# A change to a kernel

A Trainium2 kernel in raw Bass. Each change is traced through the code before it is run; then its result is given, and at the end why.

## The inputs

From the reference program:

~~~python
D_MODEL = 1024
BATCH = 1
SEQ = 512
DEPTH = 1
EPS = 1e-6
POOL_WINDOWS = (2, 4, 8, 16)
POOL_GROUPS = 4
POOL_WIDTH = D_MODEL // 2
POOL_GROUP_DIM = POOL_WIDTH // POOL_GROUPS
DN_HEADS = 8
DN_HEAD_DIM = 128
DN_WIDTH = DN_HEADS * DN_HEAD_DIM
CONV_WIDTH = 4
CHUNK = 64
PEER_HEADS = 8
N_KEYS = 128
N_EXPERTS = N_KEYS * N_KEYS
PEER_TOPK = 16
PEER_HALF = 128
PEER_QUERY_DIM = 2 * PEER_HALF
PEER_BLOCK = 64
SPLIT_POINTS = (
    POOL_WIDTH,
    POOL_WIDTH + 3 * DN_WIDTH,
    POOL_WIDTH + 4 * DN_WIDTH,
    POOL_WIDTH + 4 * DN_WIDTH + DN_HEADS,
    POOL_WIDTH + 4 * DN_WIDTH + 2 * DN_HEADS,
    POOL_WIDTH + 4 * DN_WIDTH + 2 * DN_HEADS + D_MODEL,
)
IN_COLS = POOL_WIDTH + 4 * DN_WIDTH + 2 * DN_HEADS + 2 * D_MODEL
HEAD_DIM = 64
NSA_HEADS = 8
NSA_KV_HEADS = 2
SWA_HEADS = 8
SWA_KV_HEADS = 2
CMP_BLOCK = 32
CMP_STRIDE = 16
CMP_HIDDEN = 256
SLC_BLOCK = 64
N_SELECT = 16
NSA_WINDOW = 512
SWA_WINDOW = 128
Q_BLOCK = 128
RMS_EPS = 1e-6
NEG = -1e30
def setup_inputs(seed=0):
    out = dict(first_inputs(seed))
    for name, value in second_inputs(seed + 1).items():
        if name != "x":
            out[name + "_2"] = value
    return out
def setup_inputs(seed=0):
    import zlib
    import numpy as np
    out = dict(_drawn_inputs(seed))
    spreads = {}
    factors = {'b_ada_2': 4.03, 'g_post_2': 2.67, 'pe_cmp_k_2': 64.0, 'pe_cmp_v_2': 8.0}
    for name, (base, spread) in spreads.items():
        noise = np.random.default_rng([zlib.crc32(name.encode()), seed]).standard_normal(out[name].shape)
        drawn = base * np.exp(spread * noise) if base else spread * noise
        out[name] = __import__('jax').numpy.asarray(drawn.astype(out[name].dtype))
    for name, factor in factors.items():
        out[name] = (out[name] * factor).astype(out[name].dtype)
    return out
~~~

## The kernel

This version passes the check below. Parts that the changes do not touch are left out, as marked.

~~~python
import numpy as np
import concourse.bass as bass
from concourse import mybir
from contextlib import ExitStack
D = 1024
S = 512
P = 128
KT = D // P
TT = S // P
HEADS = 8
HD = 128
TOPK = 16
# ... lines 13 to 17 left out
ND = 384
# ... lines 19 to 22 left out
AHEAD = 32
# ... lines 24 to 28 left out
LEVELS = 7
# ... lines 30 to 53 left out
class Steps:
    def __init__(self, sem, first, names):
        self.sem, self.at = sem, {}
        for name in first:
            self.at[0, name] = len(self.at) + 1
        for rnd in range(HEADS // 2):
            for name in names:
                if name[0] != "+":
                    self.at[rnd, name] = len(self.at) + 1
                elif rnd < HEADS // 2 - 1:
                    self.at[rnd + 1, name[1:]] = len(self.at) + 1
    def done(self, rnd, name):
        return self.at[rnd, name]
def program(nc, x_in, stream, params_in, consts_in, keys_in, out):
# ... lines 68 to 77 left out
    with ExitStack() as ctx:
        def sb(name, cols, dt=f32):
            return ctx.enter_context(nc.sbuf_tensor(name, [P, cols], dt))
        def sem(name):
            return ctx.enter_context(nc.semaphore(name))
# ... lines 83 to 91 left out
        work = sb("work", 31600)
        ps = ctx.enter_context(nc.psum_tensor("ps", [P, 8, 512], f32))
        def const(name):
            a, w = CONST[name]
            return consts[:, a:a + w]
# ... lines 97 to 99 left out
        ident, ones, upper, iota = (const(n) for n in ("ident", "ones", "upper", "iota"))
        ADA_PART, ADA_BANK = (0, 32, 64), 4
        def view(base, at, *dims):
            n = int(np.prod(dims))
            assert at + n <= base.shape[1], (at, dims)
            v = base[:, at:at + n]
            if len(dims) == 1:
                return v
            names = "abcde"[:len(dims)]
            return v.rearrange(f"p ({' '.join(names)}) -> p {' '.join(names)}", **dict(zip(names, dims)))
        def over(ap, axis, n):
            v = ap.unsqueeze(axis)
            shape = list(v.shape)
            shape[axis] = n
            return v.broadcast_to(shape)
        XT = view(acts, 0, KT, S)
        XN = view(acts, KT * S, KT, S)
        class Region:
            def __init__(self, base, at=0):
                self.base, self.at = base, at
            def take(self, *dims):
                v = view(self.base, self.at, *dims)
# ... lines 122 to 134 left out
        r1 = Region(work)
# ... lines 136 to 138 left out
        pool_tmp = Region(work, SIDE - 2 * (16 + S)).take(2, 16 + S)
        RAW, CONV = r1.take(2, 3 + S), r1.take(2, S)
        class Slot:
            def __init__(self, region):
                t = region.take
                self.sq, self.ed, self.et, self.df = t(2, S), t(TT, HD), t(TT, HD), t(TT, HD)
                self.lk, self.t, self.tt, self.vb = t(TT, HD), t(TT, HD), t(TT, HD), t(TT, HD)
                self.kt, self.state, self.r, self.vn = t(TT, HD), t(HD), t(HD), t(HD)
# ... lines 147 to 156 stand in the diff
        QP = r2.take(4, S)
        PICK_AT = r2.at
        keys = r2.take(16, P)
        SC, SC2, CAND2 = r2.take(2, TT, P), r2.take(TT, P), r2.take(TT, 128)
        V1, I1 = r2.take(TT, 16, TOPK), r2.take(TT, 16, TOPK)
        BITS = r2.take(4, 512)
# ... lines 163 to 174 left out
        VE = view(acts, GE_AT + 2 * S, 2, S)
        I1T, I2T, GTT = TR.take(LD), TR.take(LD), TR.take(LD)
        def split_at(name, base, at, *dims):
            t = nc.alloc_sbuf_tensor_at(name, [P, int(np.prod(dims))], mybir.dt.float32r, offset=base + 4 * at)
            return view(t, 0, *dims)
        XH, XL = split_at("x_hi", work_at, 0, KT, S), split_at("x_lo", work_at, 4096, KT, S)
        DH, RING_LO = split_at("down_hi", work_at, 28672, 2, 1024), split_at("ring_lo", ring_at, 0, RING, 1024)
        r3 = Region(work, 8192)
# ... lines 183 to 188 left out
        UH, KEEP = split_at("up_hi", work_at, 8192, 4, 1024), view(work, 12288, (EXPERTS_A - KEPT) // 2, TU, 2, P)
        WH, WL = split_at("act_hi", work_at, 16384, 4, LD), split_at("act_lo", work_at, 16384 + 4 * LD, 4, LD)
        HD_IN = view(work, 18432, 2, GROUP // 2, TU, 2, P)
        GG = view(work, 26624, 2, CD, RING, BLOCK_T)
        ROW = view(work, 20480, ROWS, 1024)
        YTOK = (view(work, 25600, 1024), view(work, 6144, 1024))
        Y_BACK = view(work, 4096, TU, 1024)
# ... lines 196 to 198 left out
        SEL_L, TILE_L, TILE_Q = view(PF_FLAT, 0, 2, 2 * P), view(PF_FLAT, 4 * P, 2 * P), view(PF_FLAT, 6 * P, 2 * P).bitcast(u32)
        I1F_FLAT = I1F.rearrange("p c n j -> p (c n j)")
        LOOK_T, COL_L, COL_V, COL_W = view(I1F_FLAT, 0, 2 * P), *(view(I1F_FLAT, 2 * P + x, 1) for x in range(3))
# ... lines 202 to 211 left out
        r5 = Region(work)
# ... lines 213 to 215 left out
        SQ1 = view(work, 0, KT, S)
# ... lines 217 to 219 left out
        Q_TURNED = view(work, r5.at + KT * S + 2048, 2, S)
        X_HI2, W_HI2 = split_at("xn_hi_2", work_at, r5.at, KT, S), split_at("w_hi_2", work_at, r5.at + KT * S, 2, 1024)
        assert r5.at + KT * S + 3072 <= 31600
        r6 = Region(work, 16 * S)
        KK = r6.take(5, S)
        r6 = Region(work, 30 * S)
        XC, CB, HID = r6.take(2, 2, S), r6.take(2, 16, 62), r6.take(2, 2, 62)
        GT2 = view(work, 16 * S, 16, S)
# ... lines 228 to 254 left out
        V_STEPS = ["vb", "gu", "bkk", "diff", "l", "ltm", "tt", "t"]
        V_STEPS += ["at"]
        for l in range(1, LEVELS):
            T_STEPS += [f"x{l}"] + [f"tr{l - 1}"] * (l > 1) + [f"tx{l}"]
            A_STEPS += [f"x{l}"] + [f"tt{l - 1}"] * (l > 1)
            V_STEPS += [f"u{l}"]
        T_ENDS, A_ENDS = [[], []], [[], []]
        for c in range(TT):
            V_STEPS += [f"r{c}"] * (c > 0) + [f"s{c}"] * (c < TT - 1) + [f"o{c}"]
            for p in range(2):
                T_ENDS[p] += [f"pq{c}"] * (c > 0) + [f"v{c}", f"os{c}"] + ["+sumsq"] * (c == p + 1)
                A_ENDS[p] += [f"vn{c}"] + ["+sq"] * (c == p)
# ... lines 267 to 273 stand in the diff
            "sc_done", "sc_ready", "topk_done", "cand_ready"))
        cand_used, picked, ident_half = sem("cand_used"), sem("picked"), sem("ident_half_ready")
        gd_ready, ge_ready, gate_ready = sem("gd_ready"), sem("ge_ready"), sem("gate_ready")
        turned, turned_read = sem("turned"), sem("turned_read")
        onehot_a, onehot_b, gated_a = sem("onehot_a"), sem("onehot_b"), sem("gated_a")
        ada_rows, ada_turned = sem("ada_rows"), sem("ada_turned")
# ... lines 280 to 307 left out
        UNITS = [(kind, 2 * t + side) for t in range(4) for kind in ("cmp", "slc", "win") for side in range(2)] + [("swa", h) for h in range(8)]
# ... lines 309 to 355 left out
        def pair_side(v, level, side):
            return v.rearrange("p (a s n) -> p a s n", s=2, n=2 ** level)[:, :, side, :]
# ... lines 358 to 367 left out
        block = ctx.enter_context(nc.Block())
        @block.sync
        def _(sp):
            for q in range(4):
                sp.dma_start(view(acts, q * 2 * S, 2 * S), x_in[:, q * 2 * S:(q + 1) * 2 * S]).then_inc(x_part[q], 16)
# ... lines 373 to 503 left out
        @block.gpsimd
        def _(pool):
            g_ = nc.gpsimd
# ... lines 507 to 513 left out
            first = const("first").rearrange("p (g n) -> p g n", g=4)
            for g in range(4):
                pool.wait_ge(bank_free[g], 1)
                src = XA[:, g, :]
                for x in range(g + 1):
                    dst = pool_tmp[:, x % 2, :]
                    link(g_.tensor_tensor(dst[:, 16:], src[:, 16:], src[:, 16 - 2 ** x:16 + S - 2 ** x], ALU.add))
                    src = dst
                link(g_.tensor_tensor(RS16, src[:, 16:32], first[:, g, :], ALU.mult))
                link(g_.tensor_tensor(RS16, RS16, XA[:, g, 16:32], ALU.subtract))
                link(g_.tensor_scalar(src[:, 16:], src[:, 16:], 1.0 / 2 ** (g + 1), None, ALU.mult))
                link(g_.tensor_tensor(XA[:, g, 16:], src[:, 16:], XA[:, g, 16:], ALU.subtract))
                link(g_.tensor_copy(XA[:, g, 16:32], RS16))
            g_.memset(RS16, 0.0).then_inc(pool_ready, 1)
            def add_squares(sq, ready, before, done):
                for k in range(1, KT - 1):
                    pool.wait_ge(ready, before + k + 1)
                    last = g_.tensor_tensor(sq[:, k, :], sq[:, k, :], sq[:, k - 1, :], ALU.add)
# ... lines 532 to 535 left out
            for r in range(HEADS // 2):
                def each(fn, steps=1):
                    for p in range(2):
                        if own[p]:
                            pool.wait_ge(dG[p].sem, own[p])
                        fn(p, 2 * r + p, slots[p])
                        own[p] += steps
                def mask(p, h, s):
                    pool.wait_ge(dA[p].sem, dA[p].done(r, "sq"))
                    if r:
                        pool.wait_ge(dT[p].sem, dT[p].done(r - 1, "turn_o"))
                    g_.tensor_tensor(s.lk, over(const("strict"), 1, TT), over(beta[:, :, h], 2, P), ALU.mult)\
                        .then_inc(dG[p].sem, 1)
                def kdec(p, h, s):
# ... lines 550 to 564 stand in the diff
            for d in range(KT):
                pool.wait_ge(bank_free[d % 4], (60 + d) // 4 + 1)
                g_.tensor_tensor(XN[:, d, :], GT[:, d, :], GT[:, 8 + d, :], ALU.add).then_inc(merged, 1)
            add_squares(SQ1, norm_sq, SQ_FFN, norm_acc)
            for h in range(8):
                pool.wait_ge(topk_done, 2 * h + 2)
# ... lines 571 to 573 left out
                g_.tensor_tensor(CAND[:, :, 0:64].rearrange("p c (a b) -> p c a b", a=4),
                                 over(a[:, :, 0:4], 3, 16), over(b, 2, 4), ALU.add)
                g_.tensor_tensor(CAND[:, :, 64:112].rearrange("p c (a b) -> p c a b", a=12),
                                 over(a[:, :, 4:16], 3, 4), over(b[:, :, 0:4], 2, 12), ALU.add).then_inc(cand_ready, 1)
# ... lines 578 to 648 left out
            for d in range(KT):
                pool.wait_ge(bank_free[(121 + d) % 4], (121 + d) // 4 + 1)
                g_.tensor_tensor(XN[:, d, :], GT2[:, d, :], GT2[:, 8 + d, :], ALU.add).then_inc(merged, 1)
# ... lines 652 to 654 left out
            g_.tensor_tensor(XT[:, 1, :], XT[:, 1, :], ZZ[:, 1, :], ALU.add).then_inc(pool_out, 1)
            pool.wait_ge(dup_done, 64)
        @block.scalar
        def _(act):
# ... lines 659 to 680 left out
            def root(n, bank, eps):
                act.wait_ge(norm_sum, n)
                nc.scalar.activation(rtok, ps[:, bank, 0:TT], ACT.Sqrt, bias=eps).then_inc(rs_out, 1)
# ... lines 684 to 763 left out
            for r in range(HEADS // 2):
                def each(fn, steps=1):
                    for p in range(2):
                        if own[p]:
                            act.wait_ge(dA[p].sem, own[p])
                        fn(p, 2 * r + p, slots[p], 4 * p)
                        own[p] += steps
                def four(v):
                    return v.rearrange("p c t -> p (c t)")
                def sq(p, rnd):
                    h, s = 2 * rnd + p, slots[p]
                    if own[p]:
                        act.wait_ge(dA[p].sem, own[p])
                    nc.scalar.activation(s.sq[:, 0, :], QKV[:, h, :], ACT.Square)
                    nc.scalar.activation(s.sq[:, 1, :], QKV[:, 8 + h, :], ACT.Square).then_inc(dA[p].sem, 1)
                    own[p] += 1
                def root_qk(p, rnd):
                    act.wait_ge(dT[p].sem, dT[p].done(rnd, "sumsq"))
                    nc.scalar.activation(slots[p].rqk[:, rnd % 2, :], ps[:, 4 * p + 2, 0:8], ACT.Sqrt, bias=const("eps")[:, 0:1])\
                        .then_inc(dA[p].sem, 1)
                    own[p] += 1
                if r == 0:
                    for p in range(2):
                        sq(p, 0)
                    for p in range(2):
                        root_qk(p, 0)
                def ktok(p, h, s, b):
                    act.wait_ge(dT[p].sem, dT[p].done(r, "turn"))
                    nc.scalar.activation(four(s.kt), ps[:, b, :], ACT.Copy).then_inc(dA[p].sem, 1)
                def e(p, h, s, b):
                    act.wait_ge(dV[p].sem, dV[p].done(r, "diff"))
                    nc.scalar.activation(s.ed, s.ed, ACT.Exp, scale=-1.0)
                    nc.scalar.activation(s.et, s.et, ACT.Exp).then_inc(dA[p].sem, 1)
                    gl = ps[:, b, :].rearrange("p (c t) -> p c t", c=TT)[:, :, P - 1]
                    nc.scalar.activation(s.egl, gl, ACT.Exp)
                    nc.scalar.activation(s.edl, s.df[:, :, P - 1], ACT.Exp).then_inc(dA[p].sem, 1)
                def lts(p, h, s, b):
                    act.wait_ge(dV[p].sem, dV[p].done(r, "ltm"))
                    nc.scalar.activation(four(s.df), ps[:, b + 2, :], ACT.Copy).then_inc(dA[p].sem, 1)
                each(ktok)
                nc.scalar.activation(zero_exp[:, 6:7], eps_norm, ACT.Exp)
                if r:
                    z_high(r - 1)
                each(e, 2)
                each(lts)
# ... lines 809 to 818 stand in the diff
                def osq(c):
                    for p, s in enumerate(slots):
                        act.wait_ge(dV[p].sem, dV[p].done(r, f"o{c}"))
                        nc.scalar.activation(s.ed[:, c, :], s.t[:, c, :], ACT.Square, accum_out=s.oss[:, c:c + 1])
                more = r < HEADS // 2 - 1
                for c in range(TT):
                    def vn(p, h, s, b):
                        act.wait_ge(dT[p].sem, dT[p].done(r, f"v{c}"))
                        nc.scalar.activation(s.vn, ps[:, b + 1, 0:P], ACT.Copy).then_inc(dA[p].sem, 1)
                    each(vn)
                    if c < 2 and more:
                        sq(c, r + 1)
# ... lines 831 to 838 left out
                def oroot(p, h, s, b):
                    act.wait_ge(dV[p].sem, dV[p].done(r, f"o{TT - 1}"))
                    link(nc.scalar.activation(s.ed[:, TT - 1, :], s.t[:, TT - 1, :], ACT.Square,
                                              accum_out=s.oss[:, TT - 1:TT]))
                    nc.scalar.activation(s.ors, s.oss, ACT.Sqrt, scale=1.0 / HD, bias=const("eps")[:, 0:1])\
                        .then_inc(dA[p].sem, 1)
# ... lines 845 to 848 left out
            act.dma_start(view(acts, 0, KT * S), x_in).then_inc(x_loaded, 16)
# ... lines 850 to 1180 left out
        def _(dve):
# ... lines 1182 to 1195 left out
            def hid_low(t):
                n = nd + t
                dve.wait_ge(tile_hi, SPLIT_BEFORE[nd] + t + 1)
                v.tensor_tensor(RING_LO[:, n % RING, :], ring[:, n % RING, :], hid_tile(t).bitcast(f32),
                                ALU.subtract).then_inc(tile_lo, 1)
            def tile_low(n0, t, hi, i=None, own=None):
# ... lines 1202 to 1204 left out
                v.tensor_tensor(RING_LO[:, n % RING, :], ring[:, n % RING, :], h.bitcast(f32),
                                ALU.subtract).then_inc(tile_lo, 1)
            def x_low(j, k, src, hi, lo):
                dve.wait_ge(xn_hi, 8 * j + k + 1)
                v.tensor_tensor(lo[:, k, :], src[:, k, :], hi[:, k, :].bitcast(f32), ALU.subtract).then_inc(xn_lo, 1)
# ... lines 1210 to 1236 left out
            v.tensor_tensor(BA_LO, param("w_ba"), BA_HI.bitcast(f32), ALU.subtract).then_inc(ba_lo, 1)
# ... lines 1238 to 1259 left out
            for g in range(4):
                dve.wait_ge(yt_ready, g + 1)
                v.scalar_tensor_tensor(XA_LO[:, g, :], ps[:, 4 + g, :], param("pool_scale")[:, g:g + 1],
                                       XA_HI[:, g, :].bitcast(f32), ALU.mult, ALU.subtract).then_inc(ba_lo, 1)
# ... lines 1264 to 1271 left out
            link(v.tensor_tensor(a_in, logits[:, :, 8:16], over(param("dt_bias"), 1, TT), ALU.add))
# ... lines 1273 to 1276 left out
            v.scalar_tensor_tensor(g_log, sp_b, -1.0, over(ea, 1, TT), ALU.mult, ALU.mult).then_inc(ba_v, 1)
# ... lines 1278 to 1291 left out
            for r in range(HEADS // 2):
                def each(fn, steps=1):
                    for p in range(2):
                        if own[p]:
                            dve.wait_ge(dV[p].sem, own[p])
                        fn(p, 2 * r + p, slots[p], 4 * p)
                        own[p] += steps
                def bank(b):
                    return ps[:, b, :].rearrange("p (c t) -> p c t", c=TT)
                def rd(rnd):
                    for p, s in enumerate(slots):
                        f = s.rqk[:, rnd % 2, :]
                        dve.wait_ge(dA[p].sem, dA[p].done(rnd, "root"))
                        link(v.reciprocal(f, f))
                        v.tensor_tensor(s.sq[:, 1, :].rearrange("p (c t) -> p c t", c=TT), over(ident, 1, TT),
                                        over(f[:, TT:2 * TT], 2, P), ALU.mult).then_inc(dV[p].sem, 1)
                        own[p] += 1
                def norm_qk(rnd):
                    for p, s in enumerate(slots):
                        h, f = 8 + 2 * rnd + p, s.rqk[:, rnd % 2, 0:TT]
                        dve.wait_ge(dT[p].sem, dT[p].done(rnd, "spread"))
                        v.tensor_tensor(QKV[:, h, :], QKV[:, h, :], ps[:, 4 * p + 1, :], ALU.mult).then_inc(dV[p].sem, 1)
# ... lines 1314 to 1319 stand in the diff
                def vb(p, h, s, b):
                    dve.wait_ge(dT[p].sem, dT[p].done(r, "turn"))
                    v.tensor_tensor(s.vb, bank(b + 1), over(beta[:, :, h], 2, HD), ALU.mult).then_inc(dV[p].sem, 1)
                    v.tensor_tensor(s.gu, over(upper, 1, TT), over(g_log[:, :, h], 2, P), ALU.mult)\
                        .then_inc(dV[p].sem, 1)
                def bkk(p, h, s, b):
                    dve.wait_ge(dT[p].sem, dT[p].done(r, "gram"))
                    dve.wait_ge(dG[p].sem, dG[p].done(r, "mask"))
                    v.tensor_tensor(s.lk, bank(b + 2), s.lk, ALU.mult).then_inc(dV[p].sem, 1)
                def diff(p, h, s, b):
                    dve.wait_ge(dT[p].sem, dT[p].done(r, "decay"))
                    link(v.tensor_tensor(s.df, bank(b), over(gc[:, :, h], 2, P), ALU.subtract))
                    v.tensor_scalar(s.ed, s.df, 0.0, None, ALU.max)
                    v.scalar_tensor_tensor(s.et, s.df, 0.0, over(NOT_YET, 1, TT), ALU.min, ALU.add).then_inc(dV[p].sem, 1)
                def lower(p, h, s, b):
                    dve.wait_ge(dA[p].sem, dA[p].done(r, "e"))
                    v.tensor_tensor(s.ed, s.ed, s.lk, ALU.mult).then_inc(dV[p].sem, 1)
                def upper_kq(p, h, s, b):
                    dve.wait_ge(dT[p].sem, dT[p].done(r, "kq"))
# ... lines 1339 to 1350 stand in the diff
                    if r and fn is upper_kq:
                        z_low(r - 1)
                for l in range(1, LEVELS):
# ... lines 1354 to 1367 stand in the diff
                for c in range(TT):
                    def r_(p, h, s, b):
                        dve.wait_ge(dT[p].sem, dT[p].done(r, f"pq{c}"))
                        v.scalar_tensor_tensor(s.r, ps[:, b, 0:P], nbeg[:, c, h:h + 1], s.vb[:, c, :],
                                               ALU.mult, ALU.add).then_inc(dV[p].sem, 1)
                    def so(p, h, s, b):
                        dve.wait_ge(dT[p].sem, dT[p].done(r, f"os{c}"))
# ... lines 1375 to 1389 left out
                def dg(p, h, s, b):
                    dve.wait_ge(dA[p].sem, dA[p].done(r, "oroot"))
                    link(v.reciprocal(s.ors, s.ors))
                    v.tensor_tensor(s.lk, over(ident, 1, TT), over(s.ors, 2, P), ALU.mult).then_inc(dV[p].sem, 1)
                def fin(p, h, s, b):
                    dve.wait_ge(dT[p].sem, dT[p].done(r, "turn_o"))
# ... lines 1396 to 1420 left out
            def query_low(t):
                n = nq + t
                dve.wait_ge(tile_hi, SPLIT_BEFORE[nq] + t + 1)
                v.tensor_tensor(RING_LO[:, n % RING, :], ring[:, n % RING, :], query_tile(t).bitcast(f32),
                                ALU.subtract).then_inc(tile_lo, 1)
            def raw_low(d):
                dve.wait_ge(x_hi, d + 1)
                v.scalar_tensor_tensor(RAW_LO[:, d, :], XT[:, d, :], w_ffn[:, d:d + 1], RAW_HI[:, d, :].bitcast(f32),
                                       ALU.mult, ALU.subtract).then_inc(x_lo, 1)
# ... lines 1430 to 1458 left out
            def look_low(t):
                dve.wait_ge(look_hi, t + 1)
                hi = SH[:, t // GROUP % 2, t % GROUP, :]
                v.tensor_tensor(SL[:, t // GROUP % 2, t % GROUP, :], ring[:, (LOOK0 + t) % RING, :], hi.bitcast(f32),
                                ALU.subtract).then_inc(look_lo, 1)
# ... lines 1464 to 1500 left out
            v.tensor_copy(IDENT_H, ident).then_inc(ident_half, 1)
# ... lines 1502 to 1517 left out
            for z in range(2):
                rank = PF[:, z, :, :, :].rearrange("p c h k -> p (c h) k")
                idx = I1F.rearrange("p c (h z) j -> p (c h) z j", z=2)[:, :, z, :]
                for j in range(TOPK):
                    v.scalar_tensor_tensor(PICK[z][:, j, :].rearrange("p (n k) -> p n k", k=TOPK), rank, float(j),
                                           over(idx[:, :, j], 2, TOPK), ALU.is_equal, ALU.mult).then_inc(picked, 1)
# ... lines 1524 to 1528 left out
            v.tensor_tensor(TOP, TOP, over(GSUM, 3, TOPK), ALU.mult).then_inc(gate_ready, 1)
# ... lines 1530 to 1619 left out
            def low_act(b, i=None):
                dve.wait_ge(w_hi, nth((b + 1, 8), i))
                halves = [w[:, b % 4, :].rearrange("p (c t) -> p c t", c=TU) for w in (WL, WH)]
                v.tensor_tensor(halves[0], acts_of(b), halves[1].bitcast(f32),
                                ALU.subtract).then_inc(w_done, 1)
# ... lines 1625 to 1647 left out
            v.tensor_tensor(SHIFT[:, :, 1], mod[:, 0:KT], SHIFT[:, :, 0].bitcast(f32), ALU.subtract).then_inc(shift, 1)
            def sum_low(d):
                dve.wait_ge(x_hi, 2 * KT + d + 1)
                v.scalar_tensor_tensor(SUM_LO[:, d, :], XT[:, d, :], w_mid[:, d:d + 1], SUM_HI[:, d, :].bitcast(f32),
                                       ALU.mult, ALU.subtract).then_inc(x_lo, 1)
# ... lines 1653 to 1678 left out
            for k in range(KT + 1):
# ... lines 1680 to 1686 left out
                if k:
                    dve.wait_ge(xn_hi, 8 * X_IN2 + k)
                    v.scalar_tensor_tensor(X_LO[:, k - 1, :], XN[:, k - 1, :], mod[:, k - 1:k],
                                           X_HI2[:, k - 1, :].bitcast(f32), ALU.add, ALU.subtract).then_inc(xn_lo, 1)
            def fill_low(t):
                n = in2_seq(t)
                dve.wait_ge(tile_hi, SPLIT_BEFORE[n0] + t + 1)
                v.tensor_tensor(RING_LO[:, n % RING, :], ring[:, n % RING, :], W_HI2[:, t % 2, :].bitcast(f32),
                                ALU.subtract).then_inc(tile_lo, 1)
# ... lines 1696 to 1719 left out
            def scale(u):
# ... lines 1721 to 1726 left out
                for i in range(TT):
# ... lines 1728 to 1734 left out
                    bank, c0 = score_at(kind, i)
# ... lines 1736 to 1769 left out
            def out_low(t):
                n = no + t
                dve.wait_ge(tile_hi, SPLIT_BEFORE[no] + t + 1)
                v.tensor_tensor(RING_LO[:, n % RING, :], ring[:, n % RING, :], out_tile(t).bitcast(f32),
                                ALU.subtract).then_inc(tile_lo, 1)
# ... lines 1775 to 1822 left out
        def _(pe):
            def mm(o, lhsT, rhs, start=True, stop=True):
                return nc.tensor.matmul(o, lhsT, rhs, start=start, stop=stop, skip_group_check=True)
# ... lines 1826 to 1878 left out
            def sum_squares(sq, all_but_last, n, ready, squares, bank=SUM_BANK):
# ... lines 1880 to 1882 left out
                sum_tokens(sq, KT - 1, bank, False, True).then_inc(norm_sum, 1)
            def spread_rstd(n, bank=SUM_BANK):
                pe.wait_ge(norm_diag, n)
                mm(ps[:, bank, :], ones, RS[:, :]).then_inc(norm_bc, 1)
# ... lines 1887 to 1900 left out
            for g in range(4):
                mm(ps[:, 4 + g, :], param("pool_w")[:, g * P:(g + 1) * P], XA[:, g, 16:]).then_inc(pooly_done, 1)
            pe.wait_ge(ba_lo, 2)
            for k in range(KT):
                ks = slice(k * 16, (k + 1) * 16)
                last = three(ps[0:16, 4, :], BA_HI[:, ks], BA_LO[:, ks], X_HI1[:, k, :], X_LO[:, k, :], k == 0, k == KT - 1)
            last.then_inc(ba_done, 1)
            def pool_up(u):
                n, m = STREAM["pool_up"] + u, 52 + 2 * u
                pe.wait_ge(tile_lo, SPLIT_BEFORE[0] + n + 1)
                for o in range(2):
                    pe.wait_ge(bank_free[(m + o) % 4], (m + o) // 4)
                    for k in range(4):
                        pe.wait_ge(ba_lo, k + 2)
                        ks = slice(o * 512 + k * P, o * 512 + (k + 1) * P)
# ... lines 1916 to 1920 left out
            for c in range(TT):
                last = nc.tensor.transpose(ps[:, 5, c * 16:(c + 1) * 16], BA_ROWS[:, c * P:(c + 1) * P], ident[0:16, 0:16])
# ... lines 1923 to 1926 left out
            mm(ps[:, 6, 0:TT * 8], upper, g_log.rearrange("p c h -> p (c h)")).then_inc(gc_done, 1)
# ... lines 1928 to 1930 left out
            def fill(n):
                for x in range(filled[0], filled[0] + n):
# ... lines 1933 to 1937 left out
                    last = mm(ps[p0:p0 + 1, 3 + 4 * (j // 4), (j % 4) * P:(j % 4 + 1) * P], param("c")[:, k:k + 1],
# ... lines 1939 to 1944 left out
            for r in range(HEADS // 2):
                def each(fn):
                    for p in range(2):
                        fn(p, 2 * r + p, slots[p], 4 * p)
                def sumsq(p, rnd):
                    pe.wait_ge(dA[p].sem, dA[p].done(rnd, "sq"))
                    for x in range(8):
                        last = mm(ps[:, 4 * p + 2, x:x + 1], slots[p].sq[:, x // 4, (x % 4) * P:(x % 4 + 1) * P], ones[:, 0:1])
                    last.then_inc(dT[p].sem, 1)
                def spread(rnd):
                    for p, s in enumerate(slots):
                        pe.wait_ge(dV[p].sem, dV[p].done(rnd, "rd"))
                        mm(ps[:, 4 * p + 1, :], ones, s.sq[:, 1, :]).then_inc(dT[p].sem, 1)
                if r == 0:
                    for p in range(2):
                        sumsq(p, 0)
                    spread(0)
                def four(bank, lhsT, rhs=None):
                    for c in range(TT):
# ... lines 1964 to 1969 stand in the diff
                    four(b + 1, lambda c: QKV[:, 16 + h, c * P:(c + 1) * P])\
                        .then_inc(dT[p].sem, 1)
                    if r:
                        pe.wait_ge(dV[p].sem, dV[p].done(r - 1, "fin"))
                    four(b + 2, lambda c: QKV[:, 8 + h, c * P:(c + 1) * P], lambda c: QKV[:, 8 + h, c * P:(c + 1) * P])\
                        .then_inc(dT[p].sem, 1)
                def kq(p, h, s, b):
                    pe.wait_ge(dV[p].sem, dV[p].done(r, "vb"))
                    four(b + 1, lambda c: QKV[:, 8 + h, c * P:(c + 1) * P], lambda c: QKV[:, h, c * P:(c + 1) * P])\
                        .then_inc(dT[p].sem, 1)
                def decay(p, h, s, b):
                    pe.wait_ge(dV[p].sem, dV[p].done(r, "gu"))
                    pe.wait_ge(dA[p].sem, dA[p].done(r, "ktok"))
# ... lines 1983 to 1993 stand in the diff
                    fill(n)
                    lt(p, 2 * r + p, slots[p], 4 * p)
                for p, n in ((0, 6), (1, 6)):
                    fill(n)
# ... lines 1998 to 2017 stand in the diff
                for c in range(TT):
                    def pq(p, h, s, b):
                        pe.wait_ge(dV[p].sem, dV[p].done(r, f"o{c - 1}"))
                        mm(ps[:, b, 0:P], QKV[:, 8 + h, c * P:(c + 1) * P], s.state)
                        mm(ps[:, b, P:2 * P], QKV[:, h, c * P:(c + 1) * P], s.state).then_inc(dT[p].sem, 1)
                    def vnew(p, h, s, b):
                        pe.wait_ge(dV[p].sem, dV[p].done(r, f"r{c}" if c else f"u{LEVELS - 1}"))
                        mm(ps[:, b + 1, 0:P], s.tt[:, c, :], s.r if c else s.vb[:, 0, :]).then_inc(dT[p].sem, 1)
                    def outs(p, h, s, b):
                        pe.wait_ge(dA[p].sem, dA[p].done(r, f"vn{c}"))
                        pe.wait_ge(dG[p].sem, dG[p].done(r, "kdec"))
                        last = mm(ps[:, b + 1, P:2 * P], s.et[:, c, :], s.vn)
                        if c < TT - 1:
                            last = mm(ps[:, b + 1, 2 * P:3 * P], s.kt[:, c, :], s.vn)
                        last.then_inc(dT[p].sem, 1)
# ... lines 2033 to 2036 left out
                def turn_o(p, h, s, b):
                    pe.wait_ge(dV[p].sem, dV[p].done(r, "dg"))
                    four(b + 2, lambda c: s.t[:, c, :], lambda c: s.lk[:, c, :]).then_inc(dT[p].sem, 1)
# ... lines 2040 to 2048 left out
            for j in range(KT):
                last = mm(ps[:, ADA_BANK, 3 * j:3 * j + 3], ADA_ROWS[0:65, j * P:(j + 1) * P], ident[0:65, 0:65:32])
# ... lines 2051 to 2056 left out
            def query_pair(t, ready, hi, lo, k):
                pe.wait_ge(x_lo, ready + k + 1)
                ks = slice(k * P, (k + 1) * P)
# ... lines 2060 to 2076 left out
            for hz in range(1, 17):
                t = hz + 1
                if 4 <= t < 16:
                    pe.wait_ge(tile_lo, SPLIT_BEFORE[nq] + t + 1)
                    pe.wait_ge(bank_free[t % 4], (76 + t) // 4)
                    for k in range(KT):
                        ks = slice(k * P, (k + 1) * P)
# ... lines 2084 to 2095 left out
            def hidden(a, i=None):
# ... lines 2097 to 2099 left out
                cols = S if a < AHEAD else ND
# ... lines 2101 to 2114 left out
            def gate_tokens(x, i):
# ... lines 2116 to 2118 left out
                for u in range(4):
                    slot = 4 * (x % 4) + u
                    mm(ps[:, 4 + x % 4, u * P:(u + 1) * P], ONE_B[:, slot, :], ONE_A[:, slot, :]).then_inc(token_mm, 1)
# ... lines 2122 to 2273 left out
            def scores(u):
# ... lines 2275 to 2279 left out
                for i, own in {"cmp": ((0, 1), (2, 0), (1, 1), (3, 0)), "swa": ((1, 1), (2, 0), (0, 1), (3, 0))}.get(
# ... lines 2281 to 2288 left out
                    bank, c0 = score_at(kind, i)
# ... lines 2290 to 2307 left out
            def values(u):
# ... lines 2309 to 2313 left out
                def side(par, cols, v, pt, start, stop):
# ... lines 2315 to 2386 left out
def lay_out(inputs):
    a = {k: np.asarray(v) for k, v in inputs.items()}
    one = {k: v[0] for k, v in a.items()}
# ... lines 2390 to 2408 left out
    rows = lambda v: np.broadcast_to(v.reshape(1, -1), (P, v.size))
# ... lines 2410 to 2425 left out
    both = np.stack([one["peer_keys_1"], one["peer_keys_2"]], axis=1)
# ... lines 2427 to 2443 left out
~~~

## The check

Each version is built for the chip and then run in the instruction-level simulator with its race detector on. The run must end, and the outputs must be finite and agree with the reference within bounds. A version can fail by a data race, a semaphore race, a deadlock, NaN or inf, wrong values, a read of memory that it has not written, or a refusal by the build. The simulator fills memory that was never written with NaN and refuses most reads of bytes that still belong to an earlier tile.

## Change 1, to the kernel above

~~~diff
--- before.py
+++ after.py
@@ -147,10 +147,17 @@
                 self.rqk = t(2, 8)
                 self.egl, self.edl, self.oss, self.ors = t(TT), t(TT), t(TT), t(TT)
                 self.gu = self.sq[:, 0, :].rearrange("p (c t) -> p c t", c=TT)
-                self.x = self.sq[:, 1, :].rearrange("p (c t) -> p c t", c=TT)
+                compact = lambda v: v.rearrange("p c t -> p (c t)").rearrange("p (z c t) -> p z c t", z=2, c=TT)
+                self.lkd, self.ltd, self.lto = compact(self.lk)[:, 0], compact(self.df)[:, 0], compact(self.df)[:, 1]
+                self.td, self.ttd = compact(self.t)[:, 0], compact(self.t)[:, 1]
+                self.xd = self.sq[:, 1, 0:TT * 32].rearrange("p (c t) -> p c t", c=TT)
+                self.xo = self.sq[:, 1, 0:TT * 64].rearrange("p (c t) -> p c t", c=TT)
         slots = [Slot(Region(acts)), Slot(Region(work, SIDE))]
         ADA_ROWS = view(work, SIDE, 8 * P)
         NOT_YET = view(work, 31400, P)
+        BLOCK_D = view(work, 30592, LEVELS, 64)
+        IDENT_D = BLOCK_D[:, LEVELS - 1, :]
+        OWN = [(slice(64 * z, 64 * z + 64), slice(64 * z, 64 * z + 64)) for z in range(2)]
         IN_HI = -(-r1.at // 8) * 8
         r2 = Region(work)
         r2.take(2 * KT * S)
@@ -267,7 +274,7 @@
         dT = [Steps(sem(f"delta_pe_{p}"), ["sumsq", "spread"], T_STEPS + T_ENDS[p] + ["+spread", "turn_o"]) for p in range(2)]
         dA = [Steps(sem(f"delta_act_{p}"), ["sq", "root"], A_STEPS + A_ENDS[p] + ["+root", "oroot"]) for p in range(2)]
         dV = [Steps(sem(f"delta_dve_{p}"), ["rd", "norm"], V_STEPS + ["+rd", "dg", "+norm", "fin"]) for p in range(2)]
-        dG = [Steps(sem(f"delta_pool_{p}"), [], ["mask", "lk1", "lk2", "kdec"] + [f"lk{l}" for l in range(3, LEVELS)])
+        dG = [Steps(sem(f"delta_pool_{p}"), [], ["mask", "lk1", "lk2", "kdec"] + [f"lk{l}" for l in range(3, LEVELS - 1)])
               for p in range(2)]
         merged = sem("merged")
         sc_done, sc_ready, topk_done, cand_ready = (sem(n) for n in (
@@ -550,15 +557,14 @@
                     pool.wait_ge(dA[p].sem, dA[p].done(r, "eg"))
                     g_.tensor_tensor(s.kt, s.kt, over(s.edl, 2, HD), ALU.mult).then_inc(dG[p].sem, 1)
                 each(mask)
-                for l in range(1, LEVELS):
+                for l in range(1, LEVELS - 1):
                     def lk(p, h, s):
                         if l == 1:
                             pool.wait_ge(dA[p].sem, dA[p].done(r, "lts"))
                             pool.wait_ge(dV[p].sem, dV[p].done(r, "l"))
                         else:
                             pool.wait_ge(dT[p].sem, dT[p].done(r, f"x{l - 1}"))
-                        m = const("block")[:, l * P:(l + 1) * P]
-                        g_.tensor_tensor(s.lk, s.df, over(m, 1, TT), ALU.mult).then_inc(dG[p].sem, 1)
+                        g_.tensor_tensor(s.lkd, s.ltd, over(BLOCK_D[:, l, :], 1, TT), ALU.mult).then_inc(dG[p].sem, 1)
                     each(lk)
                     if l == 2:
                         each(kdec)
@@ -809,10 +815,19 @@
                 for l in range(1, LEVELS):
                     def x(p, h, s, b):
                         act.wait_ge(dT[p].sem, dT[p].done(r, f"x{l}"))
-                        nc.scalar.activation(four(s.x), ps[:, b, :], ACT.Copy).then_inc(dA[p].sem, 1)
+                        if l < LEVELS - 1:
+                            nc.scalar.activation(four(s.xd), ps[:, b, 0:TT * 32], ACT.Copy).then_inc(dA[p].sem, 1)
+                        else:
+                            nc.scalar.activation(four(s.xo[64:P]), ps[64:P, b, 0:TT * 64], ACT.Copy).then_inc(dA[p].sem, 1)
                         if l > 1:
                             act.wait_ge(dT[p].sem, dT[p].done(r, f"tr{l - 1}"))
-                            nc.scalar.activation(four(s.tt), ps[:, b + 1, :], ACT.Copy).then_inc(dA[p].sem, 1)
+                        if 1 < l < LEVELS - 1:
+                            nc.scalar.activation(four(s.ttd), ps[:, b + 1, 0:TT * 64], ACT.Copy).then_inc(dA[p].sem, 1)
+                        elif l > 1:
+                            for rows, cols in reversed(OWN):
+                                last = nc.scalar.activation(s.tt[rows, :, cols], ps[rows, b + 1, 0:TT * 64]
+                                                            .rearrange("p (c t) -> p c t", c=TT), ACT.Copy)
+                            last.then_inc(dA[p].sem, 1)
                     each(x, 1 if l == 1 else 2)
                     if r == HEADS // 2 - 1 and l in (2, 3, 4):
                         hid_high(l - 2)
@@ -1314,6 +1329,12 @@
                         v.tensor_scalar(f, f, HD ** -0.5, None, ALU.mult)
                         own[p] += 1
                 if r == 0:
+                    for rows, cols in OWN:
+                        v.tensor_copy(BLOCK_D[rows, 0:LEVELS - 1, :],
+                                      const("block").rearrange("p (l n) -> p l n", n=P)[rows, 0:LEVELS - 1, cols])
+                        v.tensor_copy(IDENT_D[rows, :], ident[rows, cols])
+                    for s in slots:
+                        v.memset(s.tt[64:P, :, 0:64], 0.0)
                     rd(0)
                     norm_qk(0)
                     link(v.tensor_scalar(NOT_YET, upper, 1.0, 1e30, ALU.subtract, ALU.mult))
@@ -1339,12 +1360,13 @@
                     v.tensor_tensor(s.et, bank(b + 1), s.et, ALU.mult).then_inc(dV[p].sem, 1)
                 def level0(p, h, s, b):
                     dve.wait_ge(dT[p].sem, dT[p].done(r, "lt"))
-                    v.tensor_tensor(s.tt, bank(b + 2), over(const("block")[:, 0:P], 1, TT), ALU.mult).then_inc(dV[p].sem, 1)
+                    v.tensor_tensor(s.ttd, ps[:, b + 2, 0:TT * 64].rearrange("p (c t) -> p c t", c=TT),
+                                    over(BLOCK_D[:, 0, :], 1, TT), ALU.mult).then_inc(dV[p].sem, 1)
                     dve.wait_ge(dV[p].sem, dV[p].done(r, "ltm"))
-                    v.tensor_tensor(s.tt, over(ident, 1, TT), s.tt, ALU.subtract).then_inc(dV[p].sem, 1)
+                    v.tensor_tensor(s.ttd, over(IDENT_D, 1, TT), s.ttd, ALU.subtract).then_inc(dV[p].sem, 1)
                 def t1(p, h, s, b):
                     dve.wait_ge(dT[p].sem, dT[p].done(r, "t1"))
-                    v.tensor_copy(s.t, bank(b)).then_inc(dV[p].sem, 1)
+                    v.tensor_copy(s.td.rearrange("p c t -> p (c t)"), ps[:, b, 0:TT * 64]).then_inc(dV[p].sem, 1)
                 for fn, steps in ((vb, 2), (bkk, 1), (diff, 1), (lower, 1), (level0, 2),
                                   (t1, 1), (upper_kq, 1)):
                     each(fn, steps)
@@ -1354,14 +1376,13 @@
                     def up(p, h, s, b):
                         dve.wait_ge(dT[p].sem, dT[p].done(r, f"tx{l}"))
                         dve.wait_ge(dV[p].sem, dV[p].done(r, "t" if l == 1 else f"u{l - 1}"))
-                        def less(x, side, pb):
-                            o = pair_side(x, l, side)
-                            return v.tensor_tensor(o, o, ps[:, b + 2, pb:pb + 256].rearrange("p (a n) -> p a n", n=2 ** l),
-                                                   ALU.subtract)
                         if l < LEVELS - 1:
-                            less(s.t.rearrange("p c t -> p (c t)"), 0, 0).then_inc(dV[p].sem, 1)
+                            o = pair_side(s.td.rearrange("p c t -> p (c t)"), l, 0)
+                            v.tensor_tensor(o, o, ps[:, b + 2, 0:TT * 32].rearrange("p (a n) -> p a n", n=2 ** l),
+                                            ALU.subtract).then_inc(dV[p].sem, 1)
                         else:
-                            less(s.tt.rearrange("p c t -> p (c t)"), 1, 256).then_inc(dV[p].sem, 1)
+                            v.tensor_scalar(s.tt[0:64, :, 64:P], ps[0:64, b + 2, 0:TT * 64].rearrange("p (c t) -> p c t", c=TT),
+                                            -1.0, None, ALU.mult).then_inc(dV[p].sem, 1)
                     each(up)
                     if r == HEADS // 2 - 1 and l in (2, 3, 4):
                         hid_low(l - 2)
@@ -1964,6 +1985,10 @@
                         o = ps[:, bank, c * P:(c + 1) * P]
                         last = mm(o, lhsT(c), rhs(c)) if rhs else nc.tensor.transpose(o, lhsT(c), ident)
                     return last
+                def diagonal(bank, n, c, lhsT, rhs=lambda rows: IDENT_D[rows, :]):
+                    for rows, cols in OWN:
+                        last = mm(ps[rows, bank, c * n:(c + 1) * n], lhsT(rows, cols), rhs(rows))
+                    return last
                 def turn(p, h, s, b):
                     pe.wait_ge(dV[p].sem, dV[p].done(r, "norm"))
                     four(b, lambda c: QKV[:, 8 + h, c * P:(c + 1) * P])
@@ -1983,11 +2008,16 @@
                     mm(ps[:, b, :], ones, s.gu.rearrange("p c t -> p (c t)")).then_inc(dT[p].sem, 1)
                 def lt(p, h, s, b):
                     pe.wait_ge(dV[p].sem, dV[p].done(r, "l"))
-                    four(b + 2, lambda c: s.ed[:, c, :]).then_inc(dT[p].sem, 1)
+                    for c in range(TT):
+                        diagonal(b + 2, 64, c, lambda rows, cols: s.ed[rows, c, cols])
+                        last = mm(ps[0:64, b + 2, (TT + c) * 64:(TT + c + 1) * 64], s.ed[64:P, c, 0:64], IDENT_D[64:P, :])
+                    last.then_inc(dT[p].sem, 1)
                 def t1(p, h, s, b):
                     pe.wait_ge(dV[p].sem, dV[p].done(r, "tt"))
                     pe.wait_ge(dA[p].sem, dA[p].done(r, "lts"))
-                    four(b, lambda c: s.tt[:, c, :]).then_inc(dT[p].sem, 1)
+                    for c in range(TT):
+                        last = diagonal(b, 64, c, lambda rows, cols: s.ttd[rows, c, :])
+                    last.then_inc(dT[p].sem, 1)
                 for fn in (turn, decay, kq):
                     each(fn)
                 for p, n in ((0, 15), (1, 3)):
@@ -1998,20 +2028,28 @@
                     t1(p, 2 * r + p, slots[p], 4 * p)
                 for l in range(1, LEVELS):
                     def lx(p, h, s, b):
-                        pe.wait_ge(dG[p].sem, dG[p].done(r, f"lk{l}"))
+                        if l < LEVELS - 1:
+                            pe.wait_ge(dG[p].sem, dG[p].done(r, f"lk{l}"))
                         pe.wait_ge(dV[p].sem, dV[p].done(r, "t" if l == 1 else f"u{l - 1}"))
-                        four(b, lambda c: s.lk[:, c, :], lambda c: s.t[:, c, :]).then_inc(dT[p].sem, 1)
+                        for c in range(TT):
+                            if l < LEVELS - 1:
+                                last = diagonal(b, 32, c, lambda rows, cols: s.lkd[rows, c, :],
+                                                lambda rows: pair_side(s.td[rows, c, :], l, 0))
+                            else:
+                                last = mm(ps[64:P, b, c * 64:(c + 1) * 64], s.lto[0:64, c, :], s.td[0:64, c, :])
+                        last.then_inc(dT[p].sem, 1)
                         if l > 1:
                             pe.wait_ge(dV[p].sem, dV[p].done(r, "at"))
-                            four(b + 1, lambda c: s.t[:, c, :]).then_inc(dT[p].sem, 1)
+                            for c in range(TT):
+                                last = diagonal(b + 1, 64, c, lambda rows, cols: s.td[rows, c, :])
+                            last.then_inc(dT[p].sem, 1)
                     def tx(p, h, s, b):
                         pe.wait_ge(dA[p].sem, dA[p].done(r, f"x{l}" if l == 1 else f"tt{l - 1}"))
                         for c in range(TT):
                             if l < LEVELS - 1:
-                                last = mm(ps[:, b + 2, c * 64:(c + 1) * 64], s.tt[:, c, :], pair_side(s.x[:, c, :], l, 0))
+                                last = diagonal(b + 2, 32, c, lambda rows, cols: s.ttd[rows, c, :], lambda rows: s.xd[rows, c, :])
                             else:
-                                last = mm(ps[:, b + 2, 256 + c * 64:256 + (c + 1) * 64], s.x[:, c, :],
-                                          pair_side(s.tt[:, c, :], l, 1))
+                                last = mm(ps[0:64, b + 2, c * 64:(c + 1) * 64], s.xo[64:P, c, :], s.tt[64:P, c, 64:P])
                         last.then_inc(dT[p].sem, 1)
                     each(lx)
                     each(tx)
~~~

### Trace

1. The hunks, in order.
- Slot: `s.x` goes. New views: `lkd`, `ltd`, `lto` (halves of `lk`, `df`), `td`, `ttd` (the two halves of `s.t`), `xd`, `xo` in `sq[:,1]`. `BLOCK_D` at `work` 30592, 7×64; `IDENT_D`; `OWN`.
- `dG`: step `lk6` is dropped.
- Pool `lk`: l = 1..5, on `lkd`, `ltd`, `BLOCK_D`.
- ScalarE `x`: copies banks b, b+1 into `xd`/`xo`, `ttd`/`s.tt`.
- VectorE, r == 0: fills `BLOCK_D` and `IDENT_D`, memsets a quarter of `s.tt`.
- VectorE `level0`, `t1`, `up`: compact operands, banks b, b+2.
- TensorE: `diagonal`, two 64-partition matmuls per chunk; `lt`, `t1`, `lx`, `tx` rewritten.

2. Does `BLOCK_D` overlap anything? It spans 30592 to 30592+448 = 31040, below `NOT_YET` at 31400. Slot 1 takes 1024 + 8×512 + 3×128 + 16 + 16 = 5536 floats from `SIDE`. The value of `SIDE` is left out, so that overlap cannot be settled. `XH`, `DH` end at 30720 and reach into the range; their use times are left out.

3. Are `BLOCK_D` and `IDENT_D` written before they are read? The four copies carry no increment, but `rd(0)` follows on VectorE and increments `dV`. TensorE `lt` waits `dV "l"`, Pool `lk1` waits `dV "l"`, and `level0` runs under `dve.wait_ge(dV[p].sem, own[p])`. All come after a later VectorE increment. Partitions 0:64 and 64:128 are both filled, levels 0..5 and 6. Each copy has one SBUF input, so the two-quadrant hang does not arise.

4. Do the semaphore counts still match? Pool per round: mask, lk1, lk2, kdec, lk3, lk4, lk5 = 7 increments; the list has 4 + 3 = 7. `lx` skips the `dG` wait at l = 6, where `"lk6"` would be no key. TensorE per level: `lx` one increment, plus one if l > 1, `tx` one, matching `x`, `tr`, `tx`. ScalarE: one at l = 1, two for l = 2..6, matching `each(x, 1 if l == 1 else 2)`. VectorE `level0` two, `t1` one, `up` one. The counts agree in every round.

5. Is unwritten PSUM read? `lt` writes bank b+2 columns 0:256 on all partitions and columns 256:512 on partitions 0:64 only. `lts` copies the whole bank into `s.df`. Partitions 64:128, columns 256:512 still hold the gram from `turn`, which wrote all 512 columns. They are finite, and `lto` is read only as `s.lto[0:64]`. Every matmul has `start=True`, which clears bits and leaves data.

6. Aliasing of `td` and `ttd` inside `s.t`. `td` is floats 0:256 and `ttd` is 256:512, disjoint. TensorE `tx{l-1}` reads `ttd`; ScalarE rewrites it after `tr{l-1}`, which follows `tx{l-1}` on TensorE. `up` writes `td` after `tx{l}`, later than `x{l}` and `tr{l-1}`, its readers. The first write of `ttd` in round r waits `dT "lt"`, after `turn_o` of round r-1 read `s.t`. `xd` is rewritten after `x{l}`, which follows `tx{l-1}`. These orders hold.

7. `s.tt` at the last level. ScalarE writes the diagonal quarters at `tt5`; VectorE `u6` writes rows 0:64, columns 64:128 after `tx6`; the memset covers rows 64:128, columns 0:64. `vnew` waits `u6` and reads all four quarters, each written. Nothing printed overwrites the zero quarter in later rounds. Whether the memset is ordered after the earlier users of `acts` depends on lines 1278 to 1291, left out.

8. The last-level algebra. With T = (I+L)⁻¹, T21 = −T22 L21 T11. `lto` holds L21ᵀ, so `mm(ps[64:P], lto[0:64], td[0:64])` gives xo = L21 T11. `mm(ps[0:64], xo[64:P], tt[64:P, c, 64:P])` gives xoᵀ T22ᵀ = (T22 L21 T11)ᵀ, and `u6` negates it. The old code subtracted from zeros there, so the value is the same. For l = 1, `pair_side` of 64 columns gives 16×2 = 32 columns; for l = 5, 1×32. Four chunks give 128 columns, the width of `xd` and of `o`.

9. Do the new matmuls use different row tiles? By the Trainium skill, "TensorE: Matmul & The Clock Gate", the tile row comes from where the operands start in SBUF and the tile column from where the output starts in PSUM. In `diagonal`, z = 0 has operands at partition 0 and output at 0: tile (0,0). z = 1 has operands at 64 and output at 64: tile (64,64). The extra matmul in `lt` has operands `s.ed[64:P, ...]`, `IDENT_D[64:P]` and output `ps[0:64, b+2]`: tile (64,0). All positions are legal.

10. Do two row tiles write one bank × quadrant unsynchronised? The Trainium skill, "PSUM — Partial Sum Buffer", states that different row tiles cannot access one bank at the same time, that software must synchronise them, and that such writes into one bank × quadrant raised the collision error at four or more fp32 columns. `lt` for p = 0, bank 2, by hand:
- c = 0: row tile 0 → partitions 0:64, columns 0:64; row tile 64 → partitions 64:128, columns 0:64; row tile 64 → partitions 0:64, columns 256:320.
- c = 1: row tile 0 → partitions 0:64, columns 64:128, directly behind the previous one.
- c = 2 to 3: row tile 64 → partitions 0:64, columns 384:448, then row tile 0 → partitions 0:64, columns 192:256.

The third matmul of chunk c and the first of chunk c+1 are neighbours on different row tiles, and both write quadrants 0 and 1 of bank 2, 64 columns each. The loop has one wait before it and one increment after it. Matmuls start in order, but those on distinct row groups run concurrently, so program order does not keep them apart. This is a PSUM bank conflict, present on every schedule, first met in round 0 at `lt`.

11. Remaining places. The pair inside `diagonal` shares a bank across row tiles but in different quadrants; the measured error is per bank × quadrant, while the quoted vendor rule is per bank, so `t1`, `lx`, `tx` may count too. At l = 6, `lx` writes bank b partitions 64:128 from row tile 0; the earlier row-tile-64 writes of `x5` are separated by the `u5` wait. `tx6` writes bank b+2 partitions 0:64 from row tile 64, after the `tt5` wait, itself behind `tx5`. Dropping the `lk6` wait loses nothing: `lto` was ordered by the `lts` wait in `t1`.

12. Forecast. Counts, first writes and algebra hold. The one fault shown by the printed lines is the back-to-back pair in `lt`, two row tiles writing bank b+2, partitions 0:64, with no wait between them. It comes before any level runs, and before any wrong value could be compared. The Trainium skill does not say whether the builder refuses such a pair. The expected first failure is a PSUM bank conflict, a data race.

Verdict before the run: it fails with a data race (chance of passing: 33 in 100).

### Result

The version failed with a data race.

~~~text
PsumBankConflict: PSUM bank conflict (core 0): PE WRITE(ps) and the earlier PE WRITE(ps) both use PSUM bank 2, partitions 0-31, and nothing orders them: the earlier instruction is PE instruction #1450 and engine PE is only synchronized with PE instructions through #1426. PSUM collision: two Tensor Engine matmuls from different row tiles (stationary operands at SBUF partitions 0 and 64, tiling mode 64x64) write the same PSUM bank quadrant (partitions 0-63 and 0-63) without ordering. The PE array runs different row tiles of one tiling mode concurrently; on trn2 this is NRT error 1004 (PSUM_COLLISION) at 4 or more fp32 columns per matmul and silently wrong sums at 1-2 columns.
Prior Instruction I-13592 :  PE Matmult wait:S[delta_dve_0]>=7 out=[dt.float32@ps_set+1024:[[4096, 64], [1, 64]]] in=[dt.float32@work_set+30976:[[31600, 64], [1, 64]], dt.float32@acts_set+1024:[[8192, 64], [1, 64]]] start_tensor_calc=True stop_tensor_calc=True tile_size=(64, 64) tile_position=(0, 0) 
Current Instruction I-13594 :  PE Matmult out=[dt.float32@ps_set+1280:[[4096, 64], [1, 64]]] in=[dt.float32@work_set+2053376:[[31600, 64], [1, 64]], dt.float32@acts_set+525312:[[8192, 64], [1, 64]]] start_tensor_calc=True stop_tensor_calc=True tile_size=(64, 64) tile_position=(64, 0) 
~~~

## Trying a fix

Step 10 found it: both writes hit bank 2, partitions 0-63, in p = 0's `lt`. I-13592 is chunk 0's `diagonal` from row tile 0; I-13594 is the extra transpose into columns 256:320 from row tile 64. A full-height contraction starts it at row 0 instead.

~~~diff
--- before.py
+++ after.py
@@ -2011,5 +2011,5 @@
                     for c in range(TT):
                         diagonal(b + 2, 64, c, lambda rows, cols: s.ed[rows, c, cols])
-                        last = mm(ps[0:64, b + 2, (TT + c) * 64:(TT + c + 1) * 64], s.ed[64:P, c, 0:64], IDENT_D[64:P, :])
+                        last = mm(ps[0:64, b + 2, (TT + c) * 64:(TT + c + 1) * 64], s.ed[:, c, 0:64], ident[:, 64:P])
                     last.then_inc(dT[p].sem, 1)
                 def t1(p, h, s, b):
~~~

Columns 64:128 of `ident` are zero in rows 0:64, so the product remains the transpose of `s.ed[64:P, c, 0:64]`. Every write of `lt` to partitions 0:64 now starts at row 0; row tile 64 writes only 64:128. Counts and space stay unchanged. The opposite row tiles at level 6 sit behind waits. The main risks are how the check treats changes of tiling mode and a later overlap of `BLOCK_D` with buffers on left-out lines. Chance of passing: 80 in 100.

The patched version passed the check.

The run confirms that a contraction over all 128 partitions, from partition 0, satisfies the check; the patched version was not run on a chip. It cures the fault: in `lt`, row tile 64 now writes partitions 64:128 alone, with no wait added. It gives up the 64-row form of one matmul in three in `lt`. `diagonal`, there and in `t1`, `lx` and `tx`, still shares a bank between row tiles, in different quadrants.

## Why change 1 failed

The deciding rule stands in the message and in the Trainium skill, "PSUM — Partial Sum Buffer": unordered writes from different row tiles of one tiling mode into one bank × quadrant collide, with error 1004 from 4 fp32 columns. Each write here has 64, so a chip would be harmed too. Before the change, `four(b + 2, lambda c: s.ed[:, c, :])` contracted over all 128 partitions, so `lt` had no second row tile.

The trace in hindsight. Steps 9 and 10 decided it, by listing tile positions and output quadrants.

Step 12 is false in "the one fault … is the back-to-back pair": the reported pair comes earlier, the first and third matmul of chunk 0, with one matmul between them. Step 2 is false in "`XH`, `DH` end at 30720": `XH` ends at 8×512 = 4096, and `DH` ends at 30720.

Steps 2 and 7 left the `SIDE` overlap and the memset's order open on left-out lines. The patched version keeps both and passes. Step 11's doubt about `diagonal` is settled for the checker alone, since the patched version keeps it. The build did not refuse the pair.

To carry over. When a change splits matmuls into row tiles of 32 or 64 partitions, list each matmul's operand start partition, output bank and output partitions. Between two waits that order TensorE against itself, compare every pair, not only neighbours, for different row tiles writing one bank × quadrant.
